# A change to a kernel

A Trainium2 kernel in raw Bass. Each change is traced through the code before it is run; then its result is given, and at the end why.

## The inputs

From the reference program:

~~~python
D_MODEL = 2048
BATCH = 1
SEQ = 256
DEPTH = 2
CHUNK = 64
N_MIXERS = 3
N_RWKV = (DEPTH + 2) // N_MIXERS
N_RET = (DEPTH + 1) // N_MIXERS
N_MLSTM = DEPTH // N_MIXERS
NORM_EPS = 1e-6
RW_HEAD = 64
RW_HEADS = D_MODEL // RW_HEAD
RW_DECAY_LORA = max(32, int(round(1.8 * D_MODEL ** 0.5 / 32)) * 32)
RW_AAA_LORA = max(32, int(round(1.8 * D_MODEL ** 0.5 / 32)) * 32)
RW_MV_LORA = max(32, int(round(1.3 * D_MODEL ** 0.5 / 32)) * 32)
RW_GATE_LORA = max(32, int(round(0.6 * D_MODEL ** 0.8 / 32)) * 32)
RW_GN_EPS = 64e-5
RET_HEADS = 8
RET_DK = D_MODEL // RET_HEADS
RET_DV = 2 * D_MODEL // RET_HEADS
ROPE_BASE = 10000.0
ML_HEADS = 4
ML_DQK = D_MODEL // 2 // ML_HEADS
ML_DV = D_MODEL // ML_HEADS
ML_GATE_CAP = 15.0
D_FF = -(-8 * D_MODEL // (3 * 256)) * 256
kernel_name = 'hybrid_rwkv7_retention_mlstm_trunk'
F32 = jnp.float32
~~~

The reference program's inputs, by name, type and shape:

~~~text
x: float32 [1, 256, 2048]
positions: int32 [1, 256]
norm_mix: float32 [2, 2048]
norm_ffn: float32 [2, 2048]
norm_final: float32 [2048]
rw_mu: float32 [1, 6, 2048]
rw_w_rkv: float32 [1, 3, 2048, 2048]
rw_w0: float32 [1, 2048]
rw_w1: float32 [1, 2048, 96]
rw_w2: float32 [1, 96, 2048]
rw_a0: float32 [1, 2048]
rw_a1: float32 [1, 2048, 96]
rw_a2: float32 [1, 96, 2048]
rw_g1: float32 [1, 2048, 256]
rw_g2: float32 [1, 256, 2048]
rw_k_k: float32 [1, 2048]
rw_k_a: float32 [1, 2048]
rw_r_k: float32 [1, 32, 64]
rw_ln_w: float32 [1, 2048]
rw_ln_b: float32 [1, 2048]
rw_w_o: float32 [1, 2048, 2048]
rw_v0: float32 [1, 2048]
rw_v1: float32 [1, 2048, 64]
rw_v2: float32 [1, 64, 2048]
ret_w_in: float32 [1, 2048, 12288]
ret_gn_w: float32 [1, 4096]
ret_w_out: float32 [1, 4096, 2048]
ml_w_in: float32 [0, 2048, 6152]
ml_b_if: float32 [0, 8]
ml_hn_w: float32 [0, 2048]
ml_w_out: float32 [0, 2048, 2048]
ffn_w1: float32 [2, 2048, 5632]
ffn_w3: float32 [2, 2048, 5632]
ffn_w2: float32 [2, 5632, 2048]
~~~

## The kernel

This version passes the check below. Parts that the changes do not touch are left out, as marked.

~~~python
from contextlib import ExitStack
import numpy as np
import concourse.bass as bass
from concourse import mybir
ALU = mybir.AluOpType
ACT = mybir.ActivationFunctionType
AX_X = mybir.AxisListType.X
F32 = mybir.dt.float32
F32R = mybir.dt.float32r
I32 = mybir.dt.int32
P = 128
T = 256
D = 2048
DT = D // P
F = 5632
FT = F // P
# ... lines 17 to 20 left out
RET_HEADS = 8
RET_DK = D // RET_HEADS
RET_DV = 2 * D // RET_HEADS
ROPE_BASE = 10000.0
NORM_EPS = 1e-6
RW_GN_EPS = 64e-5
RW_HEAD = 64
PAIRS = D // P
UNIT = 2048
# ... lines 30 to 42 left out
for _name, _n in (("ident", P), ("ones", P), ("head_ones", P), ("ident2", 64), ("pair_mask", 2), ("strict_mask", 64),
                  ("chunk_mask", 2 * 2 * 64), ("scan_mask", T), ("inv_freq", 1), ("ret_decay", RET_HEADS * T)):
# ... lines 45 to 47 left out
def shape_table():
# ... lines 49 to 56 left out
    put("ones", np.ones((P, P)))
    put("head_ones", half[:, None] == half[None, :])
    put("ident2", s[:, None] == tt[None, :])
    pair = half[:, None] == np.arange(2)[None, :]
# ... lines 61 to 66 left out
    gamma = 1.0 - 2.0 ** (-5.0 - np.arange(RET_HEADS))
# ... lines 68 to 71 left out
def trunk_program(nc, x, positions, norm_mix, norm_ffn, norm_final, rw_mu, rw_w_rkv, rw_w0, rw_w1, rw_w2,
                  rw_a0, rw_a1, rw_a2, rw_g1, rw_g2, rw_k_k, rw_k_a, rw_r_k, rw_ln_w, rw_ln_b, rw_w_o,
                  ret_w_in, ret_gn_w, ret_w_out, ffn_w1, ffn_w3, ffn_w2, table, out):
    units = {}
    total = 0
    for name, n in (("decay", 2), ("rate", 2), ("key", 16), ("rec", 16), ("val", 16), ("gate", 4), ("rw_out", DT),
                    ("up0", 8 * UP_BLOCKS), ("down0", FT), ("ret", 12 * RET_HEADS), ("ret_out", 2 * DT),
                    ("up1", 8 * UP_BLOCKS), ("down1", FT)):
        units[name] = total
        total += n
    w1s = [ffn_w1[l].rearrange("(kt p) n -> p kt n", p=P) for l in range(2)]
    w3s = [ffn_w3[l].rearrange("(kt p) n -> p kt n", p=P) for l in range(2)]
    w2s = [ffn_w2[l].rearrange("(kt p) n -> p kt n", p=P) for l in range(2)]
    ret_in = ret_w_in[0].rearrange("(kt p) n -> p kt n", p=P)
    ret_out = ret_w_out[0].rearrange("(kt p) n -> p kt n", p=P)
# ... lines 87 to 89 left out
    KB = 1024
# ... lines 91 to 98 left out
    work = place("work", [P, 2, 4, T], 96 * KB)
# ... lines 100 to 107 left out
    rvar = place("rvar", [P, T], small + KB)
# ... lines 109 to 111 left out
    hid_hi = place("hid_hi", [P, FT, T], zone, F32R)
    hid_lo = place("hid_lo", [P, FT, T], zone + 44 * KB, F32R)
    x_rows = place("x_rows", [P, 2, D], zone)
    param_rows = place("param_rows", [P, PARAM_BLOCKS, P], zone + 16 * KB)
    out_rows = place("out_rows", [P, 2, D], zone)
# ... lines 117 to 119 left out
    ret_decay = place("ret_decay", [P, RET_HEADS, T], z)
# ... lines 121 to 126 left out
    y_head = place("y_head", [P, 4, T], z + 24 * KB)
    assert base + z + 28 * KB <= nc.sbuf_usable_end and base + zone + 88 * KB <= nc.sbuf_usable_end
    pos_i = place("pos_i", [P, T], z + 14 * KB, I32)
    rot_a, rot_b, rot_c, rot_d = (work[:, k // 2, 2 * (k % 2):2 * (k % 2) + 2] for k in range(4))
# ... lines 131 to 178 left out
    ident, ones = const("ident"), const("ones")
    with ExitStack() as ctx:
        def sem(name):
            return ctx.enter_context(nc.semaphore(name))
        acc = ctx.enter_context(nc.psum_tensor("acc", [P, 8, 512], F32))
# ... lines 184 to 186 left out
        unit_used = sem("unit_used")
# ... lines 188 to 193 left out
        x_ready = sem("x_ready")
        norm_sq = sem("norm_sq")
# ... lines 196 to 215 left out
        rot_done = sem("rot_done")
        v_evac = sem("v_evac")
# ... lines 218 to 221 left out
        y_evac = sem("y_evac")
        mean_done = sem("mean_done")
        centred = sem("centred")
        y_sq = sem("y_sq")
        var_done = sem("var_done")
# ... lines 227 to 232 left out
        ret_lo_done = sem("ret_lo_done")
# ... lines 234 to 238 left out
        def split_hi(act, n, off=0, parts=P, width=UNIT):
            act.wait_ge(w_loaded[n % 2], 16 * (n // 2 + 1) + 8 * off)
            if n >= 2:
                act.wait_ge(unit_used, n - 1 + off)
            nc.scalar.activation(w_hi[0:parts, n % 2, 0:width], raw[0:parts, n % 2, 0:width],
                                 ACT.Copy).then_inc(hi_done, 1)
        def split_lo(dve, n, off=0, parts=P, width=UNIT):
            dve.wait_ge(hi_done, n + 1 + off)
            nc.vector.tensor_tensor(w_lo[0:parts, n % 2, 0:width], raw[0:parts, n % 2, 0:width],
                                    w_hi[0:parts, n % 2, 0:width].bitcast(F32), ALU.subtract).then_inc(lo_done, 1)
        def unit_product(pe, n, shape, xs, tile_out, first, last, off=0, parts=P):
            pe.wait_ge(lo_done, n + 1 + off)
            rows, cols = shape
            hi = w_hi[0:parts, n % 2, 0:rows * cols].rearrange("p (k n) -> p k n", k=rows)
            lo = w_lo[0:parts, n % 2, 0:rows * cols].rearrange("p (k n) -> p k n", k=rows)
            for k in range(rows):
                a_hi, a_lo = xs(k)
                for f in range(-(-cols // P)):
                    c = slice(f * P, min((f + 1) * P, cols))
                    for m, (w, a) in enumerate(((hi, a_hi), (hi, a_lo), (lo, a_hi))):
                        mm = nc.tensor.matmul(tile_out(f), w[:, k, c], a,
                                              start=(first and k == 0 and m == 0 and f % 2 == 0),
                                              stop=(last and k == rows - 1 and m == 2), skip_group_check=True)
            mm.then_inc(unit_used, 1)
        def x_tiles(k0, pe=None, fill=None):
            def xs(k):
                if pe is not None and (k0 + k) % 4 == 0:
                    pe.wait_ge(hn_lo, 4 * fill + (k0 + k) // 4 + 1)
                return x_hi[:, k0 + k, :], x_lo[:, k0 + k, :]
            return xs
        def bank_tile(b, f):
# ... lines 270 to 275 stand in the diff
                if j >= 2:
                    act.wait_ge(norm_stat, 4 * q + j - 1)
                nc.scalar.activation(work[:, j % 2], x_res[:, 4 * j:4 * j + 4], ACT.Square).then_inc(norm_sq, 1)
            if early is not None:
                early(0)
                early(1)
            act.wait_ge(norm_var, q + 1)
            nc.scalar.activation(rstd[:], rvar[:], ACT.Sqrt).then_inc(norm_rstd, 1)
        def norm_pe(pe, q):
# ... lines 285 to 291 stand in the diff
            if early is not None:
# ... lines 293 to 299 stand in the diff
            dve.wait_ge(norm_rstd, q + 1)
        def norm_group(j, gain, gain_tile):
            for k in range(4):
                last = nc.vector.scalar_tensor_tensor(out=work[:, j % 2, k], in0=x_res[:, 4 * j + k],
                                                      scalar=param(gain, gain_tile + 4 * j + k), in1=rstd[:],
                                                      op0=ALU.mult, op1=ALU.mult)
            return last
        def fill_act(act, i, before_group=None, after_group=None):
            for j in range(4):
# ... lines 309 to 311 left out
                nc.scalar.activation(x_hi[:, 4 * j:4 * j + 4], work[:, j % 2], ACT.Copy).then_inc(hn_hi, 1)
                if after_group is not None:
                    after_group(j)
        def fill_dve(dve, i, group, after_group=None):
            def low(j):
                dve.wait_ge(hn_hi, 4 * i + j + 1)
                nc.vector.tensor_tensor(x_lo[:, 4 * j:4 * j + 4], work[:, j % 2],
# ... lines 319 to 329 left out
        def up_sp(sp, l):
            n0 = units[f"up{l}"]
            with sp.Fori(0, UP_BLOCKS) as i:
# ... lines 333 to 335 left out
        def up_act(act, l):
            n0 = units[f"up{l}"]
# ... lines 338 to 349 left out
                split_hi(act, n0 + 6, off)
                split_hi(act, n0 + 7, off)
            def silu(i):
                act.wait_ge(unit_used, 8 * i + n0 + 8)
                nc.scalar.activation(work[:, 0].rearrange("p a t -> p (a t)").rearrange("p (b s) -> p b s", b=2),
                                     acc[:, bass.ds((i % 2) * 4, 2), :], ACT.Silu).then_inc(silu_done, 1)
            def hidden_hi(i):
                act.wait_ge(up_free, UP_BLOCKS * l + 2 + i)
                nc.scalar.activation(hid_hi[:, bass.ds(4 * i, 4), :], work[:, 1], ACT.Copy).then_inc(hid_hi_done, 1)
# ... lines 359 to 365 stand in the diff
            def block(i, behind):
                off = 8 * i
                for u in range(0 if behind else 2, 3):
                    split_lo(dve, n0 + u, off)
                if behind:
                    glu(i - 1)
                for u in range(3, 7):
                    split_lo(dve, n0 + u, off)
                if behind:
                    hidden_lo(i - 1)
                split_lo(dve, n0 + 7, off)
            def glu(i):
                dve.wait_ge(silu_done, UP_BLOCKS * l + 1 + i)
                dve.wait_ge(hid_lo_done, UP_BLOCKS * l + i)
                nc.vector.tensor_tensor(work[:, 1].rearrange("p a t -> p (a t)").rearrange("p (b s) -> p b s", b=2),
                                        acc[:, bass.ds((i % 2) * 4 + 2, 2), :],
                                        work[:, 0].rearrange("p a t -> p (a t)").rearrange("p (b s) -> p b s", b=2),
                                        ALU.mult).then_inc(up_free, 1)
            def hidden_lo(i):
                dve.wait_ge(hid_hi_done, UP_BLOCKS * l + 1 + i)
                nc.vector.tensor_tensor(hid_lo[:, bass.ds(4 * i, 4), :], work[:, 1],
                                        hid_hi[:, bass.ds(4 * i, 4), :].bitcast(F32),
                                        ALU.subtract).then_inc(hid_lo_done, 1)
# ... lines 389 to 395 stand in the diff
            with pe.Fori(0, UP_BLOCKS) as i:
                pe.wait_ge(up_free, UP_BLOCKS * l + i)
                for u in range(8):
                    pe.wait_ge(hn_lo, 4 * fill + u % 4 + 1)
                    bank = (i % 2) * 4 + 2 * (u // 4)
                    unit_product(pe, n0 + u, (4, 512), x_tiles(4 * (u % 4)), lambda f: bank_tile(bank, f),
                                 u % 4 == 0, u % 4 == 3, off=8 * i)
        def out_sp(sp, stage, w, kt):
            for b in range(2):
                n0 = units[stage] + b * kt // 2
                with sp.Fori(0, kt // 4) as j:
# ... lines 407 to 428 stand in the diff
            split_lo(dve, n1)
            split_lo(dve, n1 + 1)
            add(0)
            with dve.Fori(1, kt // 4) as j:
# ... lines 433 to 442 stand in the diff
                            if isinstance(j, int):
                                return hi[:, 4 * j + 2 * u + k, :], lo[:, 4 * j + 2 * u + k, :]
                            at = bass.ds(4 * j + 2 * u + k, 1)
                            return (hi[:, at, :].rearrange("p a t -> p (a t)"), lo[:, at, :].rearrange("p a t -> p (a t)"))
                        off, n = (0, n0 + 2 * j + u) if isinstance(j, int) else (2 * j, n0 + u)
                        unit_product(pe, n, (2, 1024), xs, lambda f: bank_tile(bank, f), first and u == 0,
# ... lines 449 to 455 stand in the diff
                pair(kt // 4 - 1, False, True)
        def down_pe(pe, l):
            def before_block(b):
                pe.wait_ge(up_free, UP_BLOCKS * (l + 1) + b)
                if b == 0:
                    pe.wait_ge(hid_lo_done, UP_BLOCKS * (l + 1) - 1)
            out_pe(pe, f"down{l}", hid_hi, hid_lo, FT, before_block,
                   lambda: pe.wait_ge(hid_lo_done, UP_BLOCKS * (l + 1)))
        TWO_PI = 2.0 * np.pi
# ... lines 465 to 492 left out
        def rope_act(act):
            act.wait_ge(x_ready, 4 * (norm_of["ret"] + 1))
            act.dma_start(pos_i[:], positions.to_broadcast([P, T])).then_inc(pos_in, 16)
            c, n = TABLE_COLS["ret_decay"]
            act.dma_start(ret_decay[:], table[:, c:c + n].rearrange("p (h t) -> p h t", h=RET_HEADS)).then_inc(decay_in, 16)
# ... lines 498 to 500 left out
        n_ret = units["ret"]
        def ret_sp(sp):
            with sp.Fori(0, RET_HEADS) as h:
                off = 12 * h
                for u in range(4):
                    src = ret_in[:, 8 * (u % 2):8 * (u % 2) + 8, bass.ds(D * (u // 2) + RET_DK * h, RET_DK)]
                    load_unit(sp, n_ret + u, src, (8, RET_DK), off=off)
                for u in range(8):
                    src = ret_in[:, 4 * (u % 4):4 * (u % 4) + 4, bass.ds(2 * D * (1 + u // 4) + RET_DV * h, RET_DV)]
                    load_unit(sp, n_ret + 4 + u, src, (4, RET_DV), off=off)
        def ret_pe(pe, fill):
            def values_unit(u, off):
                n = n_ret + 4 + u
                pe.wait_ge(lo_done, n + 1 + off)
                hi = w_hi[:, n % 2, :].rearrange("p (k n) -> p k n", k=4)
                lo = w_lo[:, n % 2, :].rearrange("p (k n) -> p k n", k=4)
                for k in range(4):
                    for tt in range(2):
                        c = slice(P * tt, P * tt + P)
                        for m, (a, w) in enumerate(((x_hi, hi), (x_lo, hi), (x_hi, lo))):
                            mm = nc.tensor.matmul(acc[:, 2 + tt, :], a[:, 4 * u + k, c], w[:, k, :],
                                                  start=(u == 0 and k == 0 and m == 0),
                                                  stop=(u == 3 and k == 3 and m == 2), skip_group_check=True)
                mm.then_inc(unit_used, 1)
            def outputs(h):
                pe.wait_ge(probs_done, 1 + h)
                pe.wait_ge(v_evac, 1 + h)
                pe.wait_ge(y_var, h)
                for f in range(4):
# ... lines 530 to 532 left out
                    mm = nc.tensor.matmul(bank_tile(6, f)[:, P:T], v_rows[:, 1, c], probs[:, T:T + P], start=False,
                                          stop=True, skip_group_check=True)
                mm.then_inc(y_done, 1)
            def head_sum(h, ready, src, col, done):
                pe.wait_ge(ready, 1 + h)
                for f in range(4):
                    mm = nc.tensor.matmul(acc[:, 6, col:col + T], ones, src[:, f], start=(f == 0), stop=(f == 3),
                                          skip_group_check=True)
                mm.then_inc(done, 1)
            def scores(h):
                pe.wait_ge(rot_done, 1 + h)
                for jt in range(2):
                    for d in range(2):
                        mm = nc.tensor.matmul(acc[:, 7, T * jt:T + P * jt], qk_rot[:, 1, d, P * jt:P * jt + P],
                                              qk_rot[:, 0, d, P * jt:T], start=(jt == 0 and d == 0), stop=(d == 1),
                                              skip_group_check=True)
                mm.then_inc(scores_done, 1)
            def head(h, behind):
                off = 12 * h
                if behind:
                    pe.wait_ge(rot_done, h)
# ... lines 554 to 561 left out
                if behind:
                    head_sum(h - 1, y_evac, y_head, 0, mean_done)
                values_unit(2, off)
                values_unit(3, off)
                if behind:
                    head_sum(h - 1, y_sq, work[:, 0], T, var_done)
                scores(h)
                if behind:
                    pe.wait_ge(silu_g_done, h)
                for u in range(4):
                    unit_product(pe, n_ret + 8 + u, (4, 512), x_tiles(4 * u), lambda f: bank_tile(4, f), u == 0,
                                 u == 3, off=off)
            head(0, False)
            with pe.Fori(1, RET_HEADS) as h:
# ... lines 576 to 583 stand in the diff
            def silu(h):
                act.wait_ge(unit_used, n_ret + 12 + 12 * h)
                act.wait_ge(gated, h)
                nc.scalar.activation(two_banks(silu_g[:]), acc[:, 4:6], ACT.Silu).then_inc(silu_g_done, 1)
            def take_y(h):
                act.wait_ge(y_done, 1 + h)
                act.wait_ge(gated, h)
                nc.scalar.activation(two_banks(y_head[:]), acc[:, 6:8], ACT.Copy).then_inc(y_evac, 1)
            def square(h):
                act.wait_ge(centred, 1 + h)
                nc.scalar.activation(work[:, 0], y_head[:], ACT.Square).then_inc(y_sq, 1)
            def root(h):
                act.wait_ge(y_var, 1 + h)
                nc.scalar.activation(rstd[:], rvar[:], ACT.Sqrt).then_inc(y_rstd, 1)
            def take_v(h):
                act.wait_ge(unit_used, n_ret + 8 + 12 * h)
                act.wait_ge(y_done, h)
                nc.scalar.activation(v_rows[:], acc[:, 2:4], ACT.Copy).then_inc(v_evac, 1)
            def high(h):
                act.wait_ge(gated, 1 + h)
                nc.scalar.activation(ret_hi[:, bass.ds(4 * h, 4), :], work[:, 1], ACT.Copy).then_inc(ret_hi_done, 1)
# ... lines 605 to 620 left out
                split_hi(act, n_ret + 8, off)
                split_hi(act, n_ret + 9, off)
                if behind:
                    root(h - 1)
                take_v(h)
                split_hi(act, n_ret + 10, off)
                if behind:
                    high(h - 1)
                split_hi(act, n_ret + 11, off)
            head(0, False)
# ... lines 631 to 640 stand in the diff
                dve.wait_ge(unit_used, n_ret + 4 + 12 * h)
                dve.wait_ge(scores_done, h)
                dve.wait_ge(rot_done, h)
                if behind:
                    dve.wait_ge(ret_lo_done, h - 1)
                first, second = acc[:, 0:2, 0:T], acc[:, 0:2, T:2 * T]
                c2 = cos[:].rearrange("p (a t) -> p a t", a=1).to_broadcast([P, 2, T])
                s2 = sin[:].rearrange("p (a t) -> p a t", a=1).to_broadcast([P, 2, T])
                nc.vector.tensor_tensor(rot_a, first, c2, ALU.mult)
                nc.vector.tensor_tensor(rot_b, second, s2, ALU.mult)
# ... lines 651 to 654 left out
                nc.vector.tensor_tensor(qk_rot[:, :, 1, :], rot_c, rot_d, ALU.add).then_inc(rot_done, 1)
# ... lines 656 to 661 left out
            def centre(h):
                dve.wait_ge(mean_done, 1 + h)
                mean = acc[:, 6, 0:T]
                for f in range(4):
                    last = nc.vector.scalar_tensor_tensor(out=y_head[:, f], in0=mean, scalar=-1.0 / RET_DV,
                                                          in1=y_head[:, f], op0=ALU.mult, op1=ALU.add)
                last.then_inc(centred, 1)
            def variance(h):
                dve.wait_ge(var_done, 1 + h)
                dve.wait_ge(y_rstd, h)
                nc.vector.tensor_scalar(rvar[:], acc[:, 6, T:2 * T], 1.0 / RET_DV, NORM_EPS, ALU.mult,
                                        ALU.add).then_inc(y_eps_added, 1)
                dve.wait_ge(y_eps_added, 1 + h)
                nc.vector.reciprocal(rvar[:], rvar[:]).then_inc(y_var, 1)
            def gate(h):
                dve.wait_ge(y_rstd, 1 + h)
                r0, _ = PARAM_ROWS["ret_gn_w"]
                for f in range(4):
                    gain = prm[:, r0 + 4 * h + f:r0 + 4 * h + f + 1] if isinstance(h, int) else prm[:, bass.ds(4 * h + (r0 + f), 1)]
                    last = nc.vector.scalar_tensor_tensor(out=y_head[:, f], in0=y_head[:, f], scalar=gain, in1=rstd[:],
# ... lines 682 to 685 left out
                dve.wait_ge(ret_lo_done, h)
                nc.vector.tensor_tensor(work[:, 1], y_head[:], silu_g[:], ALU.mult).then_inc(gated, 1)
            def low(h):
                dve.wait_ge(ret_hi_done, 1 + h)
                nc.vector.tensor_tensor(ret_lo[:, bass.ds(4 * h, 4), :], work[:, 1],
                                        ret_hi[:, bass.ds(4 * h, 4), :].bitcast(F32), ALU.subtract).then_inc(ret_lo_done, 1)
            def head(h, behind):
                off = 12 * h
                for u in range(0 if behind else 2, 6):
                    split_lo(dve, n_ret + u, off)
                rotate(h, behind)
                split_lo(dve, n_ret + 6, off)
                if behind:
                    centre(h - 1)
                split_lo(dve, n_ret + 7, off)
                split_lo(dve, n_ret + 8, off)
                if behind:
                    variance(h - 1)
                split_lo(dve, n_ret + 9, off)
                decay_scores(h)
                if behind:
                    gate(h - 1)
                split_lo(dve, n_ret + 10, off)
                split_lo(dve, n_ret + 11, off)
                if behind:
                    low(h - 1)
            dve.wait_ge(rope_ready, 1)
            dve.wait_ge(decay_in, 16)
            head(0, False)
# ... lines 715 to 722 stand in the diff
        DECAY_SCALE = float(np.exp(-0.5))
        GROUPS = PAIRS * NC
        n_dec, n_rate, n_gate = (units[k] for k in ("decay", "rate", "gate"))
        MU = {"rec": 0, "decay": 1, "key": 2, "val": 3, "rate": 4, "gate": 5}
        BLOCKS_BEFORE = {"key": 0, "rec": 4, "val": 8}
        W_ROW = {"rec": 0, "key": 1, "val": 2}
        h_ready = sem("h_ready")
        h_zero = sem("h_zero")
        mix_diff = sem("mix_diff")
# ... lines 732 to 806 left out
        def lora_sp(sp, n, down, up):
            k = down.shape[1]
            load_unit(sp, n, down.rearrange("(kt p) n -> p kt n", p=P), (DT, k))
            load_unit(sp, n + 1, up.rearrange("p (a n) -> p a n", a=1), (1, D), parts=k)
        def rwkv_sp(sp):
            lora_sp(sp, n_dec, rw_w1[0], rw_w2[0])
            lora_sp(sp, n_rate, rw_a1[0], rw_a2[0])
            for name in ("key", "rec", "val"):
                w = rw_w_rkv[0, W_ROW[name]].rearrange("(kt p) n -> p kt n", p=P)
                with sp.Fori(0, 4) as i:
                    for u in range(4):
                        load_unit(sp, units[name] + u, w[:, 4 * u:4 * u + 4, bass.ds(i * 512, 512)], (4, 512), off=4 * i)
            g1 = rw_g1[0].rearrange("(kt p) n -> p kt n", p=P)
            g2 = rw_g2[0].rearrange("(kt p) n -> p kt n", p=P)
            for u in range(2):
                load_unit(sp, n_gate + u, g1[:, 8 * u:8 * u + 8, :], (8, GLORA))
            for u in range(2):
                load_unit(sp, n_gate + 2 + u, g2[:, u:u + 1, :], (1, D))
            out_sp(sp, "rw_out", rw_w_o[0].rearrange("(kt p) n -> p kt n", p=P), DT)
        POOL_DIFFS = ("rate", "key")
        def diff_pool(pool):
            pool.wait_ge(h_ready, 4)
            for n in range(4, 4 + 4 * len(POOL_DIFFS)):
                j = n % 4
                pool.wait_ge(hn_lo, n - 1)
                nc.gpsimd.tensor_tensor(work[:, j % 2], h_in[:, 4 * j:4 * j + 4, 0:T], h_in[:, 4 * j:4 * j + 4, 1:T + 1],
                                        ALU.subtract).then_inc(mix_diff, 1)
        def mixed_dve(dve, name):
            i, mu = fill_of[name], MU[name]
            def group(j):
# ... lines 837 to 843 left out
                if name not in POOL_DIFFS:
                    nc.vector.tensor_tensor(work[:, j % 2], h_in[:, 4 * j:4 * j + 4, 0:T],
                                            h_in[:, 4 * j:4 * j + 4, 1:T + 1], ALU.subtract).then_inc(mix_diff, 1)
                dve.wait_ge(mix_diff, 4 * i + j + 1)
                for k in range(4):
                    last = nc.vector.scalar_tensor_tensor(out=work[:, j % 2, k], in0=work[:, j % 2, k],
# ... lines 850 to 852 left out
            def after_group(j):
                if j == 1 and name == "rec":
                    prep_dve(dve, 2, 1)
                if j == 2 and name in BLOCKS_BEFORE or j == 2 and name == "gate":
                    split_lo(dve, units[name])
            fill_dve(dve, i, group, after_group)
            if name in BLOCKS_BEFORE or name == "gate":
                split_lo(dve, units[name] + 1)
        def take_block(act, name, i, dst, done):
            act.wait_ge(unit_used, units[name] + 4 + 4 * i)
            nc.scalar.activation(two_banks(dst), block_banks(i), ACT.Copy).then_inc(done, 1)
        def mixed_act(act, name):
            def before_group(j):
                act.wait_ge(unit_used, units[name] - 3 + j)
            def after_group(j):
                if j == 1:
                    split_hi(act, units[name])
                if j == 2 and name == "rec":
                    take_block(act, "key", 3, quad[:, SLOT_K, 12:16, :], block_free)
                if j == 3:
                    split_hi(act, units[name] + 1)
            fill_act(act, fill_of[name], before_group, after_group)
        def lora_pe(pe, name, n, which):
            if which:
                pe.wait_ge(sig_done, 1)
            unit_product(pe, n, (DT, LORA), x_tiles(0, pe, fill_of[name]), lambda f: acc[0:LORA, 0, 0:T], True, True)
# ... lines 879 to 881 left out
            unit_product(pe, n + 1, (1, D), lambda k: (lora_hi[0:LORA, 0, :], lora_lo[0:LORA, 0, :]),
# ... lines 883 to 891 left out
        def sigmoids(act, n, bias_name, slot, j):
            act.wait_ge(unit_used, n + 2)
            for kt in range(4 * j, 4 * j + 4):
                ins = nc.scalar.activation(quad[:, slot, kt, :], bank_tile(0, kt), ACT.Sigmoid, bias=param(bias_name, kt))
            ins.then_inc(sig_done, 1)
        def lora_split_dve(dve, lo, hi, src, which):
            dve.wait_ge(lora_hi_done, which + 1)
            nc.vector.tensor_tensor(lo, src, hi.bitcast(F32), ALU.subtract).then_inc(lora_lo_done, 1)
        def block_pe(pe, name, i, after=None, inside=None):
            pe.wait_ge(block_free, BLOCKS_BEFORE[name] + i)
            for u in range(4):
                pe.wait_ge(hn_lo, 4 * fill_of[name] + u + 1)
                bank = (i % 2) * 2
                unit_product(pe, units[name] + u, (4, 512), x_tiles(4 * u), lambda f: bank_tile(bank, f), u == 0,
                             u == 3, off=4 * i)
                if u == after:
                    inside()
# ... lines 909 to 930 left out
        def prep_pe(pe, i):
            pe.wait_ge(kk_sq, 1 + i)
            pe.wait_ge(kk_root, 2 * i)
            for b in range(2):
                mm = nc.tensor.matmul(acc[:, 4 + b, :], const("head_ones"), flat(prep_x[:, 1, 2 * b:2 * b + 2]))
            mm.then_inc(kk_sum, 1)
# ... lines 937 to 978 left out
        def rk_pe(pe, i):
            pe.wait_ge(rk_done, 1 + i)
            for b in range(2):
                mm = nc.tensor.matmul(acc[:, 4 + b, :], const("head_ones"), flat(rk_t[:, 2 * b:2 * b + 2]))
            mm.then_inc(rk_sum, 1)
# ... lines 984 to 998 left out
        def tri_pe(pe):
            pe.wait_ge(kk_root, 8)
            for p in range(PAIRS):
# ... lines 1002 to 1004 left out
                for c in range(NC):
                    mm = nc.tensor.matmul(acc[:, 4 + p % 2, 64 * c:64 * c + 64], b_wide[:, p % 2, c],
                                          quad[:, SLOT_A, p, 64 * c:64 * c + 64])
                mm.then_inc(tri_mm, 1)
# ... lines 1009 to 1044 left out
        def part(ap3, pair, t0, n=CHUNK):
# ... lines 1046 to 1048 left out
        def turns(eng, step):
            for g in range(8):
                step(g, 0, g)
            with eng.Fori(1, GROUPS // 8) as it:
# ... lines 1053 to 1092 left out
        def scan_pe(pe):
# ... lines 1094 to 1096 left out
            def step(g, k, least):
                (k0, s0, on0), (k1, s1, on1), (k2, s2, on2), (k3, s3, on3) = scan_parts(g, k, least)
                if on0:
                    pair, t0 = at(g, k0)
                    bank = s0 % 2
# ... lines 1102 to 1109 left out
                    for n in (SLOT_K, SLOT_B):
                        nc.tensor.matmul(acc[:, bank, P * n:P * n + P].rearrange("p (q t) -> p q t", q=2),
                                         quad_wide[:, s0, n], ar, skip_group_check=True)
                    for n in (SLOT_K, SLOT_B):
                        nc.tensor.transpose(acc[:, 2 + bank, P * n:P * n + P], flat(quad_wide[:, s0, n]), ident)
                    nc.tensor.matmul(acc[:, 2 + bank, 2 * P:2 * P + 64], v_wide[:, s0 % 4], ident2,
# ... lines 1116 to 1214 left out
        def finish_dve(dve):
# ... lines 1216 to 1229 left out
            def variance(j):
                st = y_groups(j)[1]
                dve.wait_ge(ln_sq, j + 1)
                sq = work[:, j % 2].rearrange("p a t -> p (a t)").rearrange("p (g v) -> p g v", v=64)
# ... lines 1234 to 1284 left out
        def finish_act(act):
# ... lines 1286 to 1289 left out
            for j in range(4):
# ... lines 1291 to 1293 left out
                nc.scalar.activation(flat(work[:, j % 2]), y_all[:, 4 * j:4 * j + 4].rearrange("p a c v -> p (a c v)"),
# ... lines 1295 to 1301 left out
        def finish_pe(pe):
            for p in range(PAIRS):
# ... lines 1304 to 1309 left out
                for c in range(NC):
                    o = bank_tile(2 * (p // 4 % 2), p % 4)
                    mm = nc.tensor.matmul(o[:, 64 * c:64 * c + 64], y_wide[:, p % 4, c], const("ident2"),
                                          skip_group_check=True)
                mm.then_inc(yt_mm, 1)
# ... lines 1315 to 1321 left out
        def rwkv_pe(pe):
            norm_pe(pe, norm_of["rwkv"])
# ... lines 1324 to 1328 left out
            with pe.Fori(1, 4) as i:
# ... lines 1330 to 1332 left out
            with pe.Fori(1, 4) as i:
# ... lines 1334 to 1336 left out
            with pe.Fori(1, 4) as i:
                block_pe(pe, "val", i, 1, lambda: rk_pe(pe, i - 1))
            for u in range(2):
                if u == 0:
                    pe.wait_ge(block_free, 12)
                unit_product(pe, n_gate + u, (8, GLORA), x_tiles(8 * u, pe, fill_of["gate"]), lambda f: bank_tile(0, f), u == 0, u == 1)
# ... lines 1343 to 1346 left out
            for u in range(2):
                unit_product(pe, n_gate + 2 + u, (1, D), lambda k: (glora_hi[:, u, :], glora_lo[:, u, :]),
# ... lines 1349 to 1355 left out
            def before_block(b):
# ... lines 1357 to 1360 left out
            out_pe(pe, "rw_out", att_hi, att_lo, DT, before_block, lambda: pe.wait_ge(att_lo_done, 4))
        def rwkv_act(act):
            act.sem_inc(block_free, 1)
            def early(u):
# ... lines 1365 to 1368 left out
            norm_act(act, norm_of["rwkv"], early)
            fill_act(act, fill_of["decay"])
# ... lines 1371 to 1376 left out
            fill_act(act, fill_of["rate"], before_rate)
# ... lines 1378 to 1380 left out
            def after_key(j):
                if j == 1:
                    split_hi(act, units["key"])
            fill_act(act, fill_of["key"], lambda j: act.wait_ge(unit_used, n_rate + 1), after_key)
            sigmoids(act, n_rate, "rw_a0", SLOT_B, 0)
            split_hi(act, units["key"] + 1)
            for j in range(1, 4):
                sigmoids(act, n_rate, "rw_a0", SLOT_B, j)
            def block(name, i, prep=None, take=False):
                n0 = units[name]
# ... lines 1391 to 1403 left out
            with act.Fori(1, 4) as i:
# ... lines 1405 to 1408 left out
            with act.Fori(1, 4) as i:
                block("rec", i)
            mixed_act(act, "val")
            def take_values(i):
                act.wait_ge(unit_used, units["val"] + 4 + 4 * i)
# ... lines 1414 to 1422 left out
            def val_block(i, behind):
                n0 = units["val"]
# ... lines 1425 to 1434 left out
            with act.Fori(1, 4) as i:
# ... lines 1436 to 1439 left out
            nc.scalar.activation(flat(work[:, 1, 0:2]), acc[:, 0, :], ACT.Sigmoid).then_inc(lora_act, 1)
            lora_split_act(act, glora_hi[:], work[:, 1, 0:2], 2)
# ... lines 1442 to 1445 left out
            act.dma_start(v_feat[:], v_dram).then_inc(v_loaded, 16)
            act.wait_ge(bonus_stored, 64)
            act.dma_start(flat(quad[:, SLOT_A, 4:DT]), a_dram[:, 4 * T:]).then_inc(v_loaded, 16)
            act.wait_ge(unit_used, n_gate + 4)
            nc.scalar.activation(out_gate[:, 0:8].rearrange("p a t -> p (a t)").rearrange("p (b s) -> p b s", b=4),
                                 acc[:, 0:4], ACT.Copy).then_inc(gate_out, 1)
            scan_act(act)
            act.wait_ge(s_mm, GROUPS)
            act.dma_start(bonus[:], bonus_dram).then_inc(bonus_loaded, 16)
# ... lines 1455 to 1461 stand in the diff
            nc.vector.memset(h_in[:, :, 0:1], 0.0).then_inc(h_zero, 1)
            def early(u):
                if u == 0:
                    split_lo(dve, n_dec, width=DT * LORA)
                else:
                    split_lo(dve, n_dec + 1, parts=LORA)
            norm_dve(dve, q, early)
            dve.wait_ge(h_zero, 1)
            mixed_dve(dve, "decay")
            lora_split_dve(dve, lora_lo[0:LORA], lora_hi[0:LORA], lora_mid[0:LORA], 0)
            mixed_dve(dve, "rate")
            split_lo(dve, n_rate, width=DT * LORA)
            split_lo(dve, n_rate + 1, parts=LORA)
# ... lines 1475 to 1477 left out
            for kt in range(DT):
                last = nc.vector.tensor_tensor_scan(quad[:, SLOT_R, kt], const("scan_mask"), quad[:, SLOT_A, kt], 0.0,
                                                    ALU.mult, ALU.add)
            last.then_inc(cum_done, 1)
            def block(name, i, prep=None, take=False):
                n0 = units[name]
                if not (isinstance(i, int) and i == 0):
                    split_lo(dve, n0, 4 * i)
                    split_lo(dve, n0 + 1, 4 * i)
                if take:
                    receptance(i - 1)
                split_lo(dve, n0 + 2, 4 * i)
                if prep is not None:
                    prep_dve(dve, prep, 0)
                split_lo(dve, n0 + 3, 4 * i)
            def receptance(i):
                dve.wait_ge(unit_used, units["rec"] + 4 + 4 * i)
# ... lines 1495 to 1497 left out
            with dve.Fori(1, 3) as i:
# ... lines 1499 to 1506 left out
            with dve.Fori(1, 4) as i:
# ... lines 1508 to 1524 left out
            def val_block(i, behind):
                n0 = units["val"]
                if behind:
                    split_lo(dve, n0, 4 * i)
                    split_lo(dve, n0 + 1, 4 * i)
                    rk(i - 1)
                split_lo(dve, n0 + 2, 4 * i)
                split_lo(dve, n0 + 3, 4 * i)
# ... lines 1533 to 1536 left out
            with dve.Fori(1, 4) as i:
# ... lines 1538 to 1540 left out
            lora_split_dve(dve, glora_lo[:], glora_hi[:], work[:, 1, 0:2], 2)
            split_lo(dve, n_gate + 2)
            split_lo(dve, n_gate + 3)
            make_bonus(3)
            dve.wait_ge(unit_used, n_gate + 4)
            nc.vector.tensor_copy(out_gate[:, 8:16].rearrange("p a t -> p (a t)").rearrange("p (b s) -> p b s", b=4),
                                  acc[:, 4:8]).then_inc(gate_out, 1)
            nc.vector.memset(state[:], 0.0).then_inc(state_zero, 1)
            scan_dve(dve)
            dve.wait_ge(s_done, GROUPS)
# ... lines 1551 to 1557 stand in the diff
        fill_of = {name: i for i, name in enumerate(fills)}
        def normed_act(act, name):
            norm_act(act, norm_of[name], lambda u: split_hi(act, units[name] + u))
            fill_act(act, fill_of[name])
        def normed_dve(dve, name, gain, gain_tile):
            norm_dve(dve, norm_of[name], lambda u: split_lo(dve, units[name] + u))
            fill_dve(dve, fill_of[name], lambda j: norm_group(j, gain, gain_tile))
        param_pieces = []
        for name, src in (("norm_mix", norm_mix), ("norm_ffn", norm_ffn), ("norm_final", norm_final),
                          ("rw_mu", rw_mu), ("rw_w0", rw_w0), ("rw_a0", rw_a0), ("rw_k_k", rw_k_k),
# ... lines 1568 to 1572 left out
            done = 0
            while done < n:
                first, blk = (r + done) % P, (r + done) // P
                k = min(n - done, P - first)
                param_pieces.append((param_rows[first:first + k, blk, :], rows[done:done + k, :]))
                done += k
# ... lines 1579 to 1582 left out
        def _(sp):
# ... lines 1584 to 1588 left out
            for l in range(2):
                up_sp(sp, l)
                out_sp(sp, f"down{l}", w2s[l], FT)
                if l == 0:
                    ret_sp(sp)
                    out_sp(sp, "ret_out", ret_out, 2 * DT)
            for j in range(4):
                sp.wait_ge(out_ready, j + 1)
                sp.dma_start(out_dram[:, :, 512 * j:512 * j + 512],
                             out_rows[:, :, 512 * j:512 * j + 512]).then_inc(out_stored, 16)
            sp.wait_ge(out_stored, 64)
        @block.gpsimd
        def _(pool):
            rwkv_pool(pool)
        @block.scalar
        def _(act):
            rwkv_act(act)
# ... lines 1606 to 1617 stand in the diff
                nc.scalar.activation(out_rows[:, :, 512 * j:512 * j + 512], acc[:, 2 * (j % 2):2 * (j % 2) + 2],
                                     ACT.Copy).then_inc(out_ready, 1)
        @block.vector
        def _(dve):
            dve.sem_inc(up_free, 1)
            for b in range(PARAM_BLOCKS):
                dve.wait_ge(params_t, PARAM_BLOCKS)
                k = rows_of_block[b]
                nc.vector.tensor_copy(prm[:, P * b:P * b + k], acc[:, 6, P * b:P * b + k]).then_inc(params_ready, 1)
            for j in range(4):
                dve.wait_ge(x_turned, j + 1)
                nc.vector.tensor_copy(two_banks(x_res[:, 4 * j:4 * j + 4]),
                                      acc[:, 2 * (j % 2):2 * (j % 2) + 2]).then_inc(x_ready, 1)
            dve.wait_ge(params_ready, PARAM_BLOCKS)
            k_a, _ = PARAM_ROWS["rw_k_a"]
            nc.vector.tensor_scalar(prm[:, K_A_REST:K_A_REST + DT], prm[:, k_a:k_a + DT], -1.0, 1.0, ALU.mult,
                                    ALU.add).then_inc(k_rest_ready, 1)
            rwkv_dve(dve)
# ... lines 1636 to 1647 stand in the diff
                    dve.wait_ge(out_turned, j - 1)
                norm_group(j, "norm_final", 0).then_inc(hn_ready, 1)
        @block.tensor
        def _(pe):
            pe.wait_ge(tables_in, table_loads)
            for b in range(PARAM_BLOCKS):
                k = rows_of_block[b]
                mm = nc.tensor.transpose(acc[:, 6, P * b:P * b + k], param_rows[0:k, b, :], ident[0:k, 0:k])
                mm.then_inc(params_t, 1)
            pe.wait_ge(rows_in, 16)
            for j in range(4):
                if j >= 2:
                    pe.wait_ge(x_ready, j - 1)
                for k in range(4):
                    for tt in range(2):
                        mm = nc.tensor.transpose(bank_tile(2 * (j % 2), k)[:, P * tt:P * tt + P],
                                                 x_rows[:, tt, P * (4 * j + k):P * (4 * j + k) + P], ident)
                mm.then_inc(x_turned, 1)
            rwkv_pe(pe)
            for l in range(2):
                norm_pe(pe, norm_of[f"up{l}"])
                up_pe(pe, l, fill_of[f"up{l}"])
# ... lines 1670 to 1685 stand in the diff
                if j >= 2:
                    pe.wait_ge(out_ready, j - 1)
                for tt in range(2):
                    for k in range(4):
                        mm = nc.tensor.transpose(acc[:, 2 * (j % 2) + tt, P * k:P * k + P],
                                                 work[:, j % 2, k, P * tt:P * tt + P], ident)
                mm.then_inc(out_turned, 1)
_INS = ['x', 'positions', 'norm_mix', 'norm_ffn', 'norm_final', 'rw_mu', 'rw_w_rkv', 'rw_w0', 'rw_w1', 'rw_w2',
        'rw_a0', 'rw_a1', 'rw_a2', 'rw_g1', 'rw_g2', 'rw_k_k', 'rw_k_a', 'rw_r_k', 'rw_ln_w', 'rw_ln_b', 'rw_w_o',
        'ret_w_in', 'ret_gn_w', 'ret_w_out', 'ffn_w1', 'ffn_w3', 'ffn_w2']
def kernel(**inputs):
# ... lines 1697 to 1706 left out
    args.append(nc.dram_tensor("out_0", (1, T, D), F32, kind="ExternalOutput").ap())
# ... lines 1708 to 1710 left out
~~~

## The check

Each version is built for the chip and then run in the instruction-level simulator with its race detector on. The run must end, and the outputs must be finite and agree with the reference within bounds. A version can fail by a data race, a semaphore race, a deadlock, NaN or inf, wrong values, a read of memory that it has not written, or a refusal by the build. The simulator fills memory that was never written with NaN and refuses most reads of bytes that still belong to an earlier tile.

## Change 1, to the kernel above

~~~diff
--- before.py
+++ after.py
@@ -270,6 +270,8 @@
             if isinstance(b, int):
                 return acc[:, b + f // 2, T * (f % 2):T * (f % 2) + T]
             return acc[:, bass.ds(b + f // 2, 1), T * (f % 2):T * (f % 2) + T].rearrange("p a t -> p (a t)")
+        def norm_bank(q):
+            return 3 if q == norm_of["up1"] else 7
         def norm_act(act, q, early=None):
             for j in range(4):
                 act.wait_ge(x_ready, 4 * q + j + 1)
@@ -285,7 +287,7 @@
             for j in range(4):
                 pe.wait_ge(norm_sq, 4 * q + j + 1)
                 for k in range(4):
-                    mm = nc.tensor.matmul(acc[:, 7, 0:T], ones, work[:, j % 2, k], start=(j == 0 and k == 0),
+                    mm = nc.tensor.matmul(acc[:, norm_bank(q), 0:T], ones, work[:, j % 2, k], start=(j == 0 and k == 0),
                                           stop=(j == 3 and k == 3))
                 mm.then_inc(norm_stat, 1)
         def norm_dve(dve, q, early=None):
@@ -293,7 +295,7 @@
                 early(0)
                 early(1)
             dve.wait_ge(norm_stat, 4 * q + 4)
-            nc.vector.tensor_scalar(rvar[:], acc[:, 7, 0:T], 1.0 / D, NORM_EPS, ALU.mult,
+            nc.vector.tensor_scalar(rvar[:], acc[:, norm_bank(q), 0:T], 1.0 / D, NORM_EPS, ALU.mult,
                                     ALU.add).then_inc(norm_eps_added, 1)
             dve.wait_ge(norm_eps_added, q + 1)
             nc.vector.reciprocal(rvar[:], rvar[:]).then_inc(norm_var, 1)
@@ -359,7 +361,9 @@
             block(0, False)
             with act.Fori(1, UP_BLOCKS) as i:
                 block(i, True)
+            split_hi(act, units[f"down{l}"])
             silu(UP_BLOCKS - 1)
+            split_hi(act, units[f"down{l}"] + 1)
             hidden_hi(UP_BLOCKS - 1)
         def up_dve(dve, l):
             n0 = units[f"up{l}"]
@@ -389,7 +393,9 @@
             block(0, False)
             with dve.Fori(1, UP_BLOCKS) as i:
                 block(i, True)
+            split_lo(dve, units[f"down{l}"])
             glu(UP_BLOCKS - 1)
+            split_lo(dve, units[f"down{l}"] + 1)
             hidden_lo(UP_BLOCKS - 1)
         def up_pe(pe, l, fill):
             n0 = units[f"up{l}"]
@@ -407,22 +413,22 @@
                     for u in range(2):
                         load_unit(sp, n0 + u, w[:, bass.ds(4 * j + 2 * u, 2), 1024 * b:1024 * b + 1024], (2, 1024),
                                   off=2 * j)
-        def out_act(act, stage, kt, early=False):
+        def out_act(act, stage, kt, early):
             for b in range(2):
                 n0 = units[stage] + b * kt // 2
-                with act.Fori(1 if early and b == 0 else 0, kt // 4) as j:
+                with act.Fori(early if b == 0 else 0, kt // 4) as j:
                     for u in range(2):
                         split_hi(act, n0 + u, off=2 * j)
-        def out_dve(dve, stage, kt, early=False):
+        def out_dve(dve, stage, kt, early, banks=(4, 0)):
             n0 = units[stage]
             def add(b):
                 for g in range(2):
                     dve.wait_ge(unit_used, n0 + (b + 1) * kt // 2)
                     o = x_res[:, 8 * b + 4 * g:8 * b + 4 * g + 4].rearrange("p a t -> p (a t)")
                     o = o.rearrange("p (c s) -> p c s", c=2)
-                    bank = 4 * (1 - b) + 2 * g
+                    bank = banks[b] + 2 * g
                     nc.vector.tensor_tensor(o, acc[:, bank:bank + 2], o, ALU.add).then_inc(x_ready, 1)
-            with dve.Fori(1 if early else 0, kt // 4) as j:
+            with dve.Fori(early, kt // 4) as j:
                 for u in range(2):
                     split_lo(dve, n0 + u, off=2 * j)
             n1 = n0 + kt // 2
@@ -433,10 +439,10 @@
                 for u in range(2):
                     split_lo(dve, n1 + u, off=2 * j)
             add(1)
-        def out_pe(pe, stage, hi, lo, kt, before_block, before_last):
+        def out_pe(pe, stage, hi, lo, kt, before_block, before_last, banks=(4, 0), after_pair=()):
             for b in range(2):
                 n0 = units[stage] + b * kt // 2
-                bank = 4 * (1 - b)
+                bank = banks[b]
                 def pair(j, first, last):
                     for u in range(2):
                         def xs(k):
@@ -449,7 +455,13 @@
                                      last and u == 1, off=off)
                 before_block(b)
                 pair(0, True, False)
-                with pe.Fori(1, kt // 4 - 1) as j:
+                done = 1
+                for k, inside in enumerate(after_pair if b == 0 else ()):
+                    if k > 0:
+                        pair(k, False, False)
+                        done += 1
+                    inside()
+                with pe.Fori(done, kt // 4 - 1) as j:
                     pair(j, False, False)
                 if b == 0:
                     before_last()
@@ -576,8 +588,8 @@
                 head(h, True)
             h = RET_HEADS - 1
             outputs(h)
-            head_sum(h, y_evac, y_head, 0, mean_done)
-            head_sum(h, y_sq, work[:, 0], T, var_done)
+            return (lambda: head_sum(h, y_evac, y_head, 0, mean_done),
+                    lambda: head_sum(h, y_sq, work[:, 0], T, var_done))
         def two_banks(ap):
             return ap.rearrange("p a t -> p (a t)").rearrange("p (b s) -> p b s", b=2)
         def ret_act(act):
@@ -631,10 +643,17 @@
             with act.Fori(1, RET_HEADS) as h:
                 head(h, True)
             h = RET_HEADS - 1
+            n_out = units["ret_out"]
+            split_hi(act, n_out)
             silu(h)
             take_y(h)
+            split_hi(act, n_out + 1)
+            split_hi(act, n_out + 2)
             square(h)
+            split_hi(act, n_out + 3)
+            split_hi(act, n_out + 4)
             root(h)
+            split_hi(act, n_out + 5)
             high(h)
         def ret_dve(dve):
             def rotate(h, behind):
@@ -715,8 +734,15 @@
             with dve.Fori(1, RET_HEADS) as h:
                 head(h, True)
             h = RET_HEADS - 1
+            n_out = units["ret_out"]
+            split_lo(dve, n_out)
+            split_lo(dve, n_out + 1)
+            split_lo(dve, n_out + 2)
             centre(h)
+            split_lo(dve, n_out + 3)
+            split_lo(dve, n_out + 4)
             variance(h)
+            split_lo(dve, n_out + 5)
             gate(h)
             low(h)
         SLOT_K, SLOT_B, SLOT_A, SLOT_R = range(4)
@@ -1455,7 +1481,7 @@
             split_hi(act, units["rw_out"])
             split_hi(act, units["rw_out"] + 1)
             finish_act(act)
-            out_act(act, "rw_out", DT, early=True)
+            out_act(act, "rw_out", DT, 1)
         def rwkv_dve(dve):
             q = norm_of["rwkv"]
             dve.wait_ge(x_turned, 4)
@@ -1551,7 +1577,7 @@
             split_lo(dve, units["rw_out"])
             split_lo(dve, units["rw_out"] + 1)
             finish_dve(dve)
-            out_dve(dve, "rw_out", DT, early=True)
+            out_dve(dve, "rw_out", DT, 1)
         norms = ["rwkv", "up0", "ret", "up1", "final"]
         norm_of = {name: q for q, name in enumerate(norms)}
         fills = ["decay", "rate", "key", "rec", "val", "gate", "up0", "ret", "up1"]
@@ -1606,12 +1632,12 @@
             for l in range(2):
                 normed_act(act, f"up{l}")
                 up_act(act, l)
-                out_act(act, f"down{l}", FT)
+                out_act(act, f"down{l}", FT, 1)
                 if l == 0:
                     normed_act(act, "ret")
                     rope_act(act)
                     ret_act(act)
-                    out_act(act, "ret_out", 2 * DT)
+                    out_act(act, "ret_out", 2 * DT, 3)
             norm_act(act, norm_of["final"])
             for j in range(4):
                 act.wait_ge(out_turned, j + 1)
@@ -1636,12 +1662,12 @@
             for l in range(2):
                 normed_dve(dve, f"up{l}", "norm_ffn", DT * l)
                 up_dve(dve, l)
-                out_dve(dve, f"down{l}", FT)
+                out_dve(dve, f"down{l}", FT, 1)
                 if l == 0:
                     normed_dve(dve, "ret", "norm_mix", DT)
                     rope_dve(dve)
                     ret_dve(dve)
-                    out_dve(dve, "ret_out", 2 * DT)
+                    out_dve(dve, "ret_out", 2 * DT, 3, banks=(0, 4))
             norm_dve(dve, norm_of["final"])
             for j in range(4):
                 if j >= 2:
@@ -1670,16 +1696,17 @@
                 down_pe(pe, l)
                 if l == 0:
                     norm_pe(pe, norm_of["ret"])
-                    ret_pe(pe, fill_of["ret"])
+                    last_sums = ret_pe(pe, fill_of["ret"])
                     def before_block(b):
                         if b == 0:
+                            pe.wait_ge(rot_done, RET_HEADS)
+                            pe.wait_ge(v_evac, RET_HEADS)
+                            pe.wait_ge(ret_lo_done, RET_HEADS - 1)
+                        else:
                             pe.wait_ge(y_var, RET_HEADS)
                             pe.wait_ge(silu_g_done, RET_HEADS)
-                            pe.wait_ge(ret_lo_done, RET_HEADS - 1)
-                        else:
-                            pe.wait_ge(v_evac, RET_HEADS)
                     out_pe(pe, "ret_out", ret_hi, ret_lo, 2 * DT, before_block,
-                           lambda: pe.wait_ge(ret_lo_done, RET_HEADS))
+                           lambda: pe.wait_ge(ret_lo_done, RET_HEADS), banks=(0, 4), after_pair=last_sums)
             norm_pe(pe, norm_of["final"])
             for j in range(4):
                 pe.wait_ge(hn_ready, 4 * len(fills) + j + 1)
~~~

### Trace

1. The diff, in order:
- `norm_bank(q)`: the norm sums for "up1" move from bank 7 to bank 3.
- `up_act`/`up_dve`: the first two "down" units are split inside the tail of the up stage.
- `out_act`/`out_dve`: `early` becomes a start index; `banks` is added.
- `out_pe`: `banks` and `after_pair` are added.
- `ret_pe`: the last two head sums are returned as lambdas.
- `ret_act`/`ret_dve`: six "ret_out" units are split inside the tail.
- Callers: `rw_out` 1, `down` 1, `ret_out` 3 with banks (0, 4); the waits in `before_block` change.

2. Unit counts. `out_act` starts at j = `early` for b = 0 and takes units n0+2j and n0+2j+1. With 1, the hoisted units are n0 and n0+1; with 3, n0 to n0+5. The tails split exactly those, on both engines, for both layers. Block 1 starts at 0 on ACT; on DVE, n1 and n1+1 precede `add(0)` and the loop starts at 1. No unit is split twice or missed, so `hi_done` and `lo_done` stay equal to unit number plus one.

3. Up tail on ACT, l = 0, with N = `units["down0"]`. F = 5632 gives 44 hidden tiles and 11 blocks. `split_hi(N)` waits `unit_used` ≥ N-1, meaning unit N-2 has left that slot. `silu(10)` waits `8*10 + n0 + 8` = N. `split_hi(N+1)` also waits N. Could the PE's last up unit N-1 need anything behind these? It needs `lo_done` N, given by the last `split_lo(n0+7)` in `block(10)`, before the tail. DVE's `split_lo(N)` needs `hi_done` N+1, issued before `silu`; `glu(10)` then finds `silu_done`; `split_lo(N+1)` needs the ACT split after `silu`. `hidden_hi(10)` waits for `glu(10)`, and `hidden_lo(10)` for that. There is no cycle.

4. Does the earlier start let `down_pe` read unready data? `up_free` begins at 1, so `before_block(0)` at 11(l+1) means `glu(9)`, the odd block in banks 4 to 7, has been read. `hid_lo_done` ≥ 11(l+1)-1 covers hidden tiles 0 to 39. Pair 10 reads tiles 40 to 43 and stands behind `before_last`. Block 1 in banks 0 to 3 waits for `glu(10)`. These waits are intact.

5. Return of the head sums. In `ret_pe`, `h` is set to 7 before the lambdas, so late binding gives 7. In `out_pe` with `after_pair` of length 2: pair(0), mean sum, pair(1), `done` = 2, variance sum, then `Fori(2, 7)`, and pair(7). Each of the 8 pairs runs once. For an empty tuple, `done` = 1, as in the old loop.

6. Retention tail as a machine, N = `units["ret_out"]` = n_ret+96.
- ACT: split N (unit_used N-1), `silu(7)` (N), `take_y(7)` (y_done 8), split N+1 (N), split N+2 (N+1), `square` (centred 8), split N+3 (N+2), N+4 (N+3), `root` (y_var 8), N+5 (N+4), `high` (gated 8).
- DVE: splits N, N+1, N+2; `centre` (mean_done 8); N+3, N+4; `variance` (var_done 8); N+5; `gate`; `low`.
- PE: `outputs(7)`; pair 0 (units N, N+1); mean; pair 1 (N+2, N+3); variance sum; pair 2.

7. Is there a cycle? `outputs(7)` needs `probs_done` 8, `v_evac` 8 and `y_var` 7, all from the loop bodies. Unit N needs only DVE's first split. ACT's split N+2 waits for unit N, which the PE can run after `outputs(7)`; `before_block(0)` asks `rot_done` 8, `v_evac` 8, `ret_lo_done` 7, all from the head-7 bodies. Unit N+1 follows. The mean sum needs `y_evac` 8, already issued. DVE passes split N+2 and reaches `centre`; ACT squares and splits N+3; its wait N+2 is met by pair 0. Unit N+2 needs `lo_done` N+3, given before `centre`, so ACT's N+4 split passes. Unit N+3 needs DVE's split after `centre`. The variance sum needs `y_sq` 8, set by `square`. DVE reaches `variance` after split N+4, `root` follows, ACT splits N+5 (unit N+3 done), DVE splits N+5, then `gate`, `high`, `low`. Pair 7 waits `ret_lo_done` 8. Every wait is served by something ahead of it.

8. Do pairs 0 to 6 read finished heads? Pair j reads `ret_hi`/`ret_lo` tiles 4j to 4j+3, which are head j. `ret_lo_done` ≥ 7 covers heads 0 to 6, while `high(7)` and `low(7)` write tiles 28 to 31 only.

9. Banks of block 0. `bank_tile(0, f)`, f = 0 to 7, spans banks 0 to 3. Banks 0 and 1 were read by `rotate(7)`, ended by `rot_done` 8; banks 2 and 3 by `take_v(7)`, ended by `v_evac` 8. Meanwhile the mean, variance, `take_y` and `silu` work in banks 4 to 7. The head sums use `start` in bank 6, which by the Trainium skill's PSUM page clears only that bank's bits, not those of the accumulation open in banks 0 to 3. The interleaving is harmless.

10. Bank 6 itself: the mean write waits for `y_evac` 8 (ACT has read 6 and 7); the variance write waits for `y_sq` 8, hence `centred` 8, so DVE's reads of the mean are over. Block 1 in banks 4 to 7 waits `y_var` 8, behind DVE's read of the variance, and `silu_g_done` 8, behind ACT's read of banks 4 and 5. Bank 7's scores were consumed before `probs_done` 8, and `take_y` is covered through `y_evac`. The dropped waits moved to the block that needs them.

11. Norm "up1" in bank 3. ACT squares group 0 after `add(0)` g = 0 only, while g = 1 still reads banks 2 and 3. Could `norm_pe` write bank 3 under it? On the PE, `norm_pe` follows all 16 units of block 1, and units n1+2 onward need `lo_done` from DVE splits queued after both halves of `add(0)`. The VectorE page states strict FIFO and that an op does not start until the pipe has emptied, so that read is over. `add(1)` reads banks 4 to 7, apart from bank 3.

12. Afterwards DVE reads bank 3 in `norm_dve`; `up_pe` block 0 reuses banks 0 to 3 only after `hn_lo`, which DVE raises after that read. PE and DVE both call `norm_bank(q)`; other norms still follow stages ending in banks 0 to 3, so bank 7 stays right. `norm_of` is set before these functions are called.

13. `work` and `rvar`: `square(7)` writes half 0, read by the variance sum; `gate(7)` writes half 1, read by `high` and `low`. The next norm squares only after `add(0)`, queued on DVE behind `low`. `out_dve` adds banks (0, 4), matching the PE. The body of `load_unit` is left out; the order of units it feeds is unchanged.

14. No fault was found. The riskiest new access is the bank 3 norm write against `add(0)`'s second half, closed by the `lo_done` waits of block 1's later units; next is the mean sum amid an open accumulation, closed by separate banks. The forecast is that the version passes.

Verdict before the run: it passes the check (chance of passing: 92 in 100).

### Result

The version passed the check.

## Why change 1 passed

A near version failed with a data race:

~~~text
PsumBankConflict: PSUM bank conflict (core 0): DVE READ(acc) and the earlier PE WRITE(acc) both use PSUM bank 7, partitions 0-31, and nothing orders them: the earlier instruction is PE instruction #16406 and engine DVE is only synchronized with PE instructions through #16401.
Prior Instruction I-11326 :  PE Matmult wait:S[norm_sq]>=14 out=[dt.float32@acc_set+3584:[[4096, 128], [1, 256]]] in=[dt.float32@work_55_set+1024:[[2048, 128], [1, 256]], dt.float32@tab_56_set+128:[[1027, 128], [1, 128]]] start_tensor_calc=False stop_tensor_calc=False tile_size=(128, 128) tile_position=(0, 0) 
[cut]
~~~

From that version to this one:

~~~diff
--- before.py
+++ after.py
@@ -271,4 +271,6 @@
                 return acc[:, b + f // 2, T * (f % 2):T * (f % 2) + T]
             return acc[:, bass.ds(b + f // 2, 1), T * (f % 2):T * (f % 2) + T].rearrange("p a t -> p (a t)")
+        def norm_bank(q):
+            return 3 if q == norm_of["up1"] else 7
         def norm_act(act, q, early=None):
             for j in range(4):
@@ -286,5 +288,5 @@
                 pe.wait_ge(norm_sq, 4 * q + j + 1)
                 for k in range(4):
-                    mm = nc.tensor.matmul(acc[:, 7, 0:T], ones, work[:, j % 2, k], start=(j == 0 and k == 0),
+                    mm = nc.tensor.matmul(acc[:, norm_bank(q), 0:T], ones, work[:, j % 2, k], start=(j == 0 and k == 0),
                                           stop=(j == 3 and k == 3))
                 mm.then_inc(norm_stat, 1)
@@ -294,5 +296,5 @@
                 early(1)
             dve.wait_ge(norm_stat, 4 * q + 4)
-            nc.vector.tensor_scalar(rvar[:], acc[:, 7, 0:T], 1.0 / D, NORM_EPS, ALU.mult,
+            nc.vector.tensor_scalar(rvar[:], acc[:, norm_bank(q), 0:T], 1.0 / D, NORM_EPS, ALU.mult,
                                     ALU.add).then_inc(norm_eps_added, 1)
             dve.wait_ge(norm_eps_added, q + 1)
~~~

`ret_out` now runs with `banks=(0, 4)`, so its second block ends in banks 4 to 7. DVE's `add(1)` reads them, with g = 1 taking banks 6 and 7. The norm for "up1" (q = 3) can start on the PE before that: its j = 0 and j = 1 squares wait only for `x_ready` 13 and 14, both given by `add(0)`.

In the near version those sums went to `acc[:, 7, 0:T]`. The message shows a PE write after `norm_sq` ≥ 14 (4·3 + 1 + 1, so j = 1) at element 3584 = 7·512. The DVE instruction is not printed, but the counts give `add(1)` at g = 1. #16406 is the first j = 1 matmul and the four j = 0 matmuls stand before it, so #16401, the last PE instruction DVE is synchronized with, ends block 1. That read waits for block 1's `unit_used`, not for the later norm matmuls.

`return 3 if q == norm_of["up1"] else 7` prevents this. Bank 3 was last read by `add(0)` g = 1. The norm follows block 1 on the PE, and its units from n1+2 on need `lo_done` from DVE splits queued after `add(0)`. The other norms follow work that ends in banks 0 to 3, so bank 7 suits them. The rule comes from the message and the PSUM page: two engines must not touch one bank in the same partitions unordered.

The trace in hindsight. The forecast was right. Step 11 decided it: it checked bank 3 against `add(0)`'s second half and kept it apart from `add(1)` in banks 4 to 7.

Step 11 is false in "The VectorE page states strict FIFO": the PSUM and TensorE pages say that. Its "an op does not start until the pipe has emptied" omits that page's exception, that a next op which is not held starts earlier. The bank 3 order does not need it: the in-order queue and the `lo_done` waits carry it. Its "while g = 1 still reads banks 2 and 3" is false too: on ACT the squares stand behind `out_act`'s last splits, whose `unit_used` waits need block 1 units split on DVE after `add(0)`. In step 1, `banks` is added to `out_dve` only, not to `out_act`.

Step 10's "Bank 7's scores were consumed before `probs_done` 8" rests on the left-out body of `decay_scores`. The pass settles the order in the simulator only; the chip was not run.

To carry over. When a change swaps the PSUM banks of a stage's last accumulation, check which fixed bank the next stage writes first, and whether the evacuation still reading that bank is ordered before the write.
